# A change to a kernel

A Trainium2 kernel in raw Bass. Each change is traced through the code before it is run; then its result is given, and at the end why.

## The inputs

From the reference program:

~~~python
D_MODEL = 1024
BATCH = 1
SEQ = 256
DEPTH = 1
DEC_BATCH = 8
DEC_SEQ = 1
PAST_LEN = 2048
PAGE_SIZE = 128
N_META = 16
CONV_WIDTH = 31
D_CONV = D_MODEL
N_RET_HEADS = 4
RET_DK = D_MODEL // N_RET_HEADS
RET_DV = 2 * RET_DK
D_QK = N_RET_HEADS * RET_DK
D_V = N_RET_HEADS * RET_DV
CHUNK = 128
ROPE_BASE = 10000.0
N_GROUPS = 4
EXPERTS_PER_GROUP = 4
N_EXPERTS = N_GROUPS * EXPERTS_PER_GROUP
TOP_K_INNER = 2
D_EXPERT = D_MODEL // 2
EPS = 1e-6
D_IN = 2 * D_CONV + 2 * D_QK + 2 * D_V + 2 * D_MODEL
kernel_name = 'hybrid_conv_retention_hmoe_step'
_drawn_inputs = setup_inputs
def setup_inputs(seed: int = 0) -> dict:
    key = jax.random.key(seed)
    ks = jax.random.split(key, 32)
    def nrm(k, shape, scale):
        return jax.random.normal(k, shape, jnp.float32) * scale
    L = DEPTH
    return {
        'x_prompt': nrm(ks[0], (BATCH, SEQ, D_MODEL), 1.0),
        'x_sample': nrm(ks[1], (DEC_BATCH, DEC_SEQ, D_MODEL), 1.0),
        'state_ret': nrm(ks[2], (L, DEC_BATCH, N_RET_HEADS, RET_DK, RET_DV), 0.5),
        'state_conv': nrm(ks[3], (L, DEC_BATCH, CONV_WIDTH - 1, D_CONV), 0.5),
        'meta_tokens': nrm(ks[4], (N_META, D_MODEL), 1.0),
        'norm_mix_g': 1.0 + nrm(ks[5], (L, D_MODEL), 0.02),
        'w_in': nrm(ks[6], (L, D_MODEL, D_IN), D_MODEL ** -0.5),
        'b_gates': nrm(ks[7], (L, 2 * D_MODEL), 0.02),
        'conv_w': nrm(ks[8], (L, CONV_WIDTH, D_CONV), CONV_WIDTH ** -0.5),
        'conv_b': nrm(ks[9], (L, D_CONV), 0.02),
        'conv_ln_g': 1.0 + nrm(ks[10], (L, D_CONV), 0.02),
        'conv_ln_b': nrm(ks[11], (L, D_CONV), 0.02),
        'w_conv_out': nrm(ks[12], (L, D_CONV, D_MODEL), D_CONV ** -0.5),
        'ret_gn_g': 1.0 + nrm(ks[13], (L, D_V), 0.02),
        'w_ret_out': nrm(ks[14], (L, D_V, D_MODEL), D_V ** -0.5),
        'w_o': nrm(ks[15], (L, D_MODEL, D_MODEL), D_MODEL ** -0.5),
        'norm_ffn_g': 1.0 + nrm(ks[16], (L, D_MODEL), 0.02),
        'w_coarse': nrm(ks[17], (L, D_MODEL, N_GROUPS), D_MODEL ** -0.5),
        'b_coarse': nrm(ks[18], (L, N_GROUPS), 0.01),
        'w_fine': nrm(ks[19], (L, D_MODEL, N_EXPERTS), D_MODEL ** -0.5),
        'b_fine': nrm(ks[20], (L, N_EXPERTS), 0.01),
        'w_gate_e': nrm(ks[21], (L, N_EXPERTS, D_MODEL, D_EXPERT), D_MODEL ** -0.5),
        'w_up_e': nrm(ks[22], (L, N_EXPERTS, D_MODEL, D_EXPERT), D_MODEL ** -0.5),
        'w_down_e': nrm(ks[23], (L, N_EXPERTS, D_EXPERT, D_MODEL), D_EXPERT ** -0.5),
        'norm_final_g': 1.0 + nrm(ks[24], (D_MODEL,), 0.02),
    }
def setup_inputs(seed=0):
    import zlib
    import numpy as np
    out = dict(_drawn_inputs(seed))
    spreads = {}
    factors = {'b_gates': 8.0,
     'conv_ln_g': 19.187,
     'conv_ln_b': 18.75,
     'ret_gn_g': 21.54,
     'b_coarse': 22.365,
     'b_fine': 31.529,
     'norm_final_g': 7.822,
     'norm_ffn_g': 5.113}
    for name, (base, spread) in spreads.items():
        noise = np.random.default_rng([zlib.crc32(name.encode()), seed]).standard_normal(out[name].shape)
        drawn = base * np.exp(spread * noise) if base else spread * noise
        out[name] = __import__('jax').numpy.asarray(drawn.astype(out[name].dtype))
    for name, factor in factors.items():
        out[name] = (out[name] * factor).astype(out[name].dtype)
    return out
~~~

## The kernel

This version passes the check below. Parts that the changes do not touch are left out, as marked.

~~~python
import concourse.bass as bass
from concourse import mybir
from contextlib import ExitStack
import numpy as np
D = 1024
KT = D // 128
SEQ, NMETA, NSAMP = 256, 16, 8
TP = NMETA + SEQ
T = TP + NSAMP
TOKENS = [(0, 128), (128, 128), (256, T - 256)]
ARRIVAL = (0, 2, 1)
NH, DK, DV = 4, 256, 512
# ... lines 13 to 16 left out
NE, NG, DE = 16, 4, 512
# ... lines 18 to 20 left out
CAP = 128
N = T - NMETA
MT = [(0, 128), (128, 128), (256, N - 256)]
OUT = slice(NMETA, T)
ROUNDS = -(-N // CAP)
BANKS = 7
WS = 3
# ... lines 28 to 30 left out
ABSENT = 2048
LAST = (NE - 2, NE - 1)
PAR = {}
# ... lines 34 to 36 left out
    PAR[_name] = _n
# ... lines 38 to 49 left out
def laid_out_vectors(inputs):
    A = {n: np.asarray(a) for n, a in inputs.items()}
# ... lines 52 to 55 left out
    rows = [A[n].reshape(-1, 128) for n in ("norm_mix_g", "b_gates", "conv_b", "conv_ln_g", "conv_ln_b", "ret_gn_g",
# ... lines 57 to 61 left out
    put("br", np.tile(np.concatenate([A["b_coarse"][0], A["b_fine"][0]]), (128, 1)))
    return v
def laid_out_tokens(inputs):
    A = {n: np.asarray(inputs[n]) for n in ("meta_tokens", "x_prompt", "x_sample")}
    return np.concatenate([A["meta_tokens"], A["x_prompt"][0], A["x_sample"][:, 0]], 0)
# ... lines 67 to 73 stand in the diff
    c[:, 0:128] = i[:, None] < i[None, :]
# ... lines 75 to 84 stand in the diff
    def put(name, a):
        at, k = CON[name]
        c[:, at:at + k] = a
# ... lines 88 to 97 left out
    for tt, (t0, n) in enumerate(TOKENS):
# ... lines 99 to 113 left out
NMIX = len(UNITS)
NCM = NMIX // 2
EXPERT_CHUNKS = []
# ... lines 117 to 121 left out
NCE = len(EXPERT_CHUNKS)
CHUNK_AT = {_c: _k for _k, _c in enumerate(EXPERT_CHUNKS)}
UNIT = {_u: _w for _w, _u in enumerate(UNITS)}
FIRST = {}
# ... lines 126 to 135 left out
def raw_slot(c):
    return c % WS if c < NCM else (c - NCM + WS) % RS
# ... lines 138 to 157 left out
        elif s in ("cout", "wo"):
            at = u[1] * 128
            piece = A["w_conv_out" if s == "cout" else "w_o"][0][:, at:at + 256]
        elif s in ("g", "u"):
# ... lines 162 to 169 left out
FINAL = [(0, 0), (1, 0), (2, 0), (0, 1), (1, 1), (2, 1)]
def _tiles():
    add = TILES.append
    for f in range(KT):
        add((("xt", f), "D"))
    for w in range(NMIX):
        u = UNITS[w]
        s, i = u
        if s == "ret":
            if i % 2:
# ... lines 180 to 188 stand in the diff
        if STEP0 <= w < STEP0 + STEPS:
            k = w - STEP0
            if 4 <= k <= 16 and k % 4 == 0:
# ... lines 192 to 219 left out
    for tt in range(3):
# ... lines 221 to 264 left out
def build(nc, A, W, L, H2, YD, C, C2, O):
# ... lines 266 to 268 left out
    with ctx:
        def sb(name, shape, dt=f32):
            return ctx.enter_context(nc.sbuf_tensor(name, shape, dt))
        def sem(name):
            return ctx.enter_context(nc.semaphore(name))
        con = sb("con", [128, NCON])
        vec = sb("vec", [128, NVEC])
        ssq = sb("ssq", [128, 3])
        std = sb("std", [128, 3])
        warm = sb("warm", [1, 8])
        xT = sb("xT", [128, KT, N])
        raw = [sb(f"raw{i}", [128, 2048]) for i in range(WS)]
        w_hi = sb("w_hi", [128, WS, 1024], f32r)
# ... lines 282 to 288 stand in the diff
        rs2 = sb("rs2", [128, 3])
        pick = sb("pick", [80, NSAMP], f32r)
        P_two = sb("P_two", [80, 16], f32r)
        wrg = sb("wrg", [128, KT, 20])
        mixer = [("v_0", [128, 3, DV], f32), ("P", [128, 432], f32), ("v_3", [128, 3, DV], f32), ("k_tok", [128, 2, DK], f32), ("k_two", [80, DK], f32r),
                 ("v_1", [128, 3, DV], f32), ("v_2", [128, 3, DV], f32), ("v_two", [80, 2, DV], f32r), ("osb", [128, DV], f32)]
        with ExitStack() as mx:
            def mo(sets):
                out, most = {}, 0
                for s in sets:
                    size = 0
                    with ExitStack() as inner:
                        for n, shape, dt in s:
                            out[n] = inner.enter_context(nc.sbuf_tensor(n, shape, dt))
                            size += -(-int(np.prod(shape[1:])) * 4 // 32) * 32
                    most = max(most, size)
                mx.enter_context(nc.sbuf_tensor(f"hold_{s[0][0]}", [128, most // 4], f32))
                return out
# ... lines 307 to 313 stand in the diff
                     [("xs_tok", [128, 3, D], f32)],
                     [("c_hi", [128, KT, T], f32r), ("c_lo", [128, KT, T], f32r)]])
            R4 = mo([[("conv", [128, KT, T], f32)]])
            R5 = mo([[("S_ring", [128, 4, 2, DV], f32)], [("ln_sq", [128, KT, T], f32)]])
# ... lines 318 to 324 left out
        with ExitStack() as me:
            def mt(name, shape, dt=f32):
                return me.enter_context(nc.sbuf_tensor(name, shape, dt))
            def room(names, size):
                used = sum(-(-int(np.prod(t.shape[1:])) * 4 // 32) * 32 for t in names)
                assert used <= size, (used, size)
                if used < size:
                    mt(f"room_{names[0].name}", [128, (size - used) // 4])
            hs = KT * T * 4 * 2
# ... lines 334 to 340 stand in the diff
            ring_hi, ring_lo = [None] * ES, [None] * ES
            ring_hi[3], ring_lo[3] = mt("ring_hi3", [128, 2048], f32r), mt("ring_lo3", [128, 2048], f32r)
            room(early + [x_hi, x_lo, ring_hi[3], ring_lo[3]], hs + ET * T * 4 * 2)
# ... lines 344 to 348 left out
            xk = mt("xk", [128, 3, D])
            mcon = mt("mcon", [128, NMCON])
            Y = mt("Y", [128, 2, D])
# ... lines 352 to 355 left out
            pl = mt("pl", [128, 2, 3])
            count_r = mt("count_r", [128, 256], f32r)
        with ExitStack() as me:
            h2 = me.enter_context(nc.sbuf_tensor("h2", [128, 3, D], f32))
# ... lines 360 to 372 stand in the diff
        S_more = xT[:, :, :].rearrange("p k n -> p (k n)")[:, 0:4 * DV].rearrange("p (s a e) -> p s a e", s=2, a=2)
        qk, gsq, rot, S_five = R6["qk"], R6["gsq"], R7["rot"], R7["S_five"]
# ... lines 375 to 383 left out
        eps = cst("eps")
# ... lines 385 to 387 left out
        par, br = vect("par"), vect("br")
        cw = vect("cw").rearrange("p (f t) -> p f t", f=KT)
        wr = vect("wr").rearrange("p (k n) -> p k n", k=KT)
        x_in = [sem(f"x_in{i}") for i in range(3)]
        ident_in, con_in, vec_in, sc_in, xT_in = (sem(n) for n in ("ident_in", "con_in", "vec_in", "sc_in", "xT_in"))
        ones_ready = sem("ones_ready")
        table_ready, std0_ready, xs_ready = sem("table_ready"), sem("std0_ready"), sem("xs_ready")
        raw_in = [sem(f"raw_in{i}") for i in range(RS)]
        S_in = [sem(f"S_in{i}") for i in range(SLOTS)]
        S_stored = [sem(f"S_stored{i}") for i in range(SLOTS)]
        pick_ready, two_clear, vhi_ready, vlo_ready = sem("pick_ready"), sem("two_clear"), sem("vhi_ready"), sem("vlo_ready")
        phi_ready, plo_ready = sem("phi_ready"), sem("plo_ready")
        Sp_stored = [sem(f"Sp_stored{i}") for i in range(2)]
        rows_stored, y_stored = sem("rows_stored"), sem("y_stored")
        hi_ready, lo_ready = sem("hi_ready"), sem("lo_ready")
        tile_ready = sem("tile_ready")
# ... lines 404 to 410 stand in the diff
        cc_ready, csq_ready, cz_ready, chi_ready, clo_ready, csig_ready = (sem(n) for n in ("cc_ready", "csq_ready", "cz_ready", "chi_ready", "clo_ready", "csig_ready"))
        conv_step, osb_ready, rot_ready, x2_ready = sem("conv_step"), sem("osb_ready"), sem("rot_ready"), sem("x2_ready")
        ex_ready, d_ready, member_ready, pos_ready = (sem(n) for n in ("ex_ready", "d_ready", "member_ready", "pos_ready"))
        ssq_ready, std2_ready, wrg_ready, h2_ready, A_ready = (sem(n) for n in (
            "ssq_ready", "std2_ready", "wrg_ready", "h2_ready", "A_ready"))
        idx_ready, half_used, xhi_ready, aThi_ready = (sem(n) for n in ("idx_ready", "half_used", "xhi_ready", "aThi_ready"))
        chunk_hi, chunk_lo = sem("chunk_hi"), sem("chunk_lo")
        h2_out, mcon_in, g_in, zero_ready, count_ready = (sem(n) for n in ("h2_out", "mcon_in", "g_in", "zero_ready", "count_ready"))
# ... lines 419 to 425 stand in the diff
        fin_half, fin_y, fin_ssq, fin_std, fin_h = (sem(n) for n in ("fin_half", "fin_y", "fin_ssq", "fin_std", "fin_h"))
        def state(n):
# ... lines 428 to 432 left out
        def bank(name):
            return banks[TILE[name][0] % BANKS]
        def seen(e, name):
            e.wait_ge(tile_ready, TILE[name][0] + 1)
        def evacuated(e, name):
            _, f, k = TILE[name]
            if f == "F":
                e.wait_ge(fin_y, 6)
            else:
                e.wait_ge({"A": act_freed, "D": dve_freed, "K": klo_ready, "L": ylo_last}[f], k)
# ... lines 443 to 470 left out
        def scattered(rd):
            return 16 * (rd * NE // 2 - (1 if rd else 0))
# ... lines 473 to 486 left out
        def _(sp):
            for tt in ARRIVAL:
                t0, nt = TOKENS[tt]
                sp.dma_start(x_tok[0:nt, tt, :], L["tokens"][t0:t0 + nt]).then_inc(x_in[tt], 16)
            def load_weights(c):
                before = RAW_BEFORE[c]
                if before is None and c >= NCM:
                    sp.wait_ge(clo_ready, KT)
                elif before is not None:
                    if before < NCM:
                        sp.wait_ge(lo_ready, 2 * before + 2)
                    else:
                        sp.wait_ge(chunk_lo, before - NCM + 1)
                src = W[c if c < NCM else NCM + (c - NCM) % NCE]
                sp.dma_start(raw[raw_slot(c)][:, :], src).then_inc(raw_in[raw_slot(c)], 16)
            for c in range(NCM + RS + 2):
                load_weights(c)
            for tt, (t0, nt) in enumerate(MT):
                sp.wait_ge(h2_ready, 4 + tt)
                sp.dma_start(H2[t0:t0 + nt, :], h2[0:nt, tt, :]).then_inc(h2_out, 16)
            for c in range(NCM + RS + 2, NCM + NCE):
                load_weights(c)
# ... lines 509 to 518 stand in the diff
                for c in range(NCM + r * NCE, NCM + (r + 1) * NCE):
                    load_weights(c)
                rows_back(r)
            later_rounds(sp, fullest(sp), more)
            seen(sp, ("xp", NE - 1, 1, 0))
            sp.dma_start(gf_b, L["norm_final"]).then_inc(gf_in, 16)
            for tt in range(3):
                sp.wait_ge(fin_h, 2 * tt + 2)
                if tt == 2:
                    sp.dma_start(O["y_sample"][:, 0, :], xk[0:8, 2, :]).then_inc(y_stored, 16)
                else:
                    sp.dma_start(O["y_prompt"][0, tt * 128:(tt + 1) * 128], xk[:, tt, :]).then_inc(y_stored, 16)
            sp.wait_ge(y_stored, 16 * 3)
            all_stored(sp)
            for i in range(2):
                sp.wait_ge(Sp_stored[i], 16 * NH)
        @block.gpsimd
        def _(pool):
# ... lines 537 to 540 left out
            def load(n):
                h, b = n // 8, n % 8
                src = A["state_ret"][0, b, h].rearrange("(t p) e -> p t e", p=128)
                pool.dma_start(state(n)[:, :, :], src).then_inc(S_in[n % SLOTS], 16)
# ... lines 545 to 577 left out
            pool.dma_start(mcon[:, :], C2).then_inc(mcon_in, 16)
            pool.dma_start(g_b, L["norm_ffn"]).then_inc(g_in, 16)
            for i in range(2):
# ... lines 581 to 605 stand in the diff
                pool.wait_ge(idx_ready, rd + 1)
                for e in range(2):
                    gather(e, rd)
                for e in range(NE + 2):
                    if e + 2 < NE:
                        seen(pool, ("xp", e, 1, rd))
                        gather(e + 2, rd)
# ... lines 613 to 630 stand in the diff
            n = {"chain": 0}
            def link(ins):
                n["chain"] += 1
                ins.then_inc(act_chain, 1)
                act.wait_ge(act_chain, n["chain"])
# ... lines 636 to 643 left out
            def hi_chunk(k):
                c = NCM + k
                act.wait_ge(raw_in[raw_slot(c)], 16 * RAW_COUNT[c])
# ... lines 647 to 649 left out
            def squares(half):
                for tt, (t0, nt) in enumerate(MT):
                    seen(act, ("xk", half, tt))
                    n_sq = 3 * half + tt
                    if n_sq >= 2:
                        act.wait_ge(ssq_ready, n_sq - 1)
                    if n_sq == 0:
                        act.wait_ge(g_in, 16)
                    act.activation(Y[0:nt, 1, 512 * (n_sq % 2):512 * (n_sq % 2) + 512], bank(("xk", half, tt))[0:nt, :], ACT.Square,
                                   accum_out=ssq2[0:nt, tt, half:half + 1]).then_inc(ssq_ready, 1)
            def free(ins):
                ins.then_inc(act_freed, 1)
            def scaled(n):
                act.wait_ge(S_in[n % SLOTS], 16 * (n // SLOTS + 1))
                v = state(n)[:, :, :].rearrange("p t e -> p (t e)")
                act.activation(v, v, ACT.Copy, scale=GAMMA[n // 8]).then_inc(S_scaled, 1)
# ... lines 666 to 670 left out
            for tt in ARRIVAL:
# ... lines 672 to 674 left out
                act.activation(std[0:nt, tt:tt + 1], ssq[0:nt, tt:tt + 1], ACT.Sqrt, scale=1.0 / D,
                               bias=eps[0:nt, :]).then_inc(std0_ready, 1)
# ... lines 677 to 679 left out
            for f in range(KT):
                seen(act, ("xt", f))
                act.activation(h_hi[:, f, :], bank(("xt", f))[:, 0:T], ACT.Copy,
                               scale=par[:, PAR["norm_mix"] + f:PAR["norm_mix"] + f + 1]).then_inc(hhi_ready, 1)
# ... lines 684 to 688 left out
            for w in range(NMIX):
# ... lines 690 to 709 left out
                if w > FIRST["cout"] and w < FIRST["cout"] + 8:
                    f = w - 1 - FIRST["cout"]
                    act.wait_ge(m_ready, f + 1)
                    act.activation(m_hi[:, f, OUT], yb[:, f, OUT], ACT.Copy).then_inc(mhi_ready, 1)
                if s in ("q", "k"):
# ... lines 715 to 719 left out
                    free(act.activation(qk[:, p % 2, i % 2, cols], bank(("m", w))[:, cols], ACT.Copy,
                                        scale=1.0 if s == "q" else DK ** -0.5))
# ... lines 722 to 733 left out
                if s == "gret":
# ... lines 735 to 738 left out
                    free(act.activation(sg[:, g % 2, OUT], bank(("m", w))[:, OUT], ACT.Silu))
                if s == "ret" and i % 2 == 1:
                    seen(act, ("m", w))
                    if i == 1:
# ... lines 743 to 753 stand in the diff
                                        bias=par[:, PAR["b_gates"] + i:PAR["b_gates"] + 1 + i]))
                if w == FIRST["q"]:
                    act.wait_ge(con_in, 16)
                if FIRST["v"] < w <= FIRST["v"] + 16:
# ... lines 758 to 762 left out
                if STEP0 <= w < STEP0 + STEPS:
# ... lines 764 to 775 left out
                    if k < 16 and k % 4 == 0:
                        h = k // 4
                        for tt in range(2):
                            seen(act, ("kt", h, 0))
                            ins = act.activation(k_tok[:, tt, :], bank(("kt", h, 0))[:, tt * DK:tt * DK + DK], ACT.Copy,
                                                 scale=kdecay[:, tt, h:h + 1])
                        free(ins)
                        seen(act, ("kt", h, 1))
                        for q in (32, 0):
                            act.activation(k_two[q:q + 16, :], bank(("kt", h, 1))[0:16, 0:DK], ACT.Copy,
                                           scale=kdecay[0:16, 2, h:h + 1]).then_inc(khi_ready, 1)
# ... lines 787 to 884 left out
            def experts_act(rd):
# ... lines 886 to 894 left out
                for e in range(NE + 1):
# ... lines 896 to 916 left out
                    if e > 0:
                        for j in range(2):
                            ahead()
                            y, w_s = bank(("dn", e - 1, j, rd))[:, :], wslot[:, 0, e - 1:e]
                            if rd == 0 and e - 1 in LAST:
                                seen(act, ("dn", e - 1, j, rd))
                                act.activation(x_hi[:, (e - 1) % 2, 4 * j:4 * j + 4, :].rearrange("p k c -> p (k c)"), y, ACT.Copy,
                                               scale=w_s).then_inc(yhi_last, 1)
                                continue
                            if j == 0 and g >= 3:
                                act.wait_ge(y_out[(e - 1) % 2], 16 * ((g - 1) // 2 - (1 if rd else 0)))
                            seen(act, ("dn", e - 1, j, rd))
                            free(act.activation(Y[:, (e - 1) % 2, j * 512:(j + 1) * 512], y, ACT.Copy, scale=w_s))
            def again(rd):
                experts_act(rd)
                act.wait_ge(sum_done, 3 * rd)
            count = fullest(act)
# ... lines 934 to 951 stand in the diff
            def link(ins):
                n["chain"] += 1
                ins.then_inc(dve_chain, 1)
                dve.wait_ge(dve_chain, n["chain"])
            def free(ins):
                ins.then_inc(dve_freed, 1)
# ... lines 958 to 962 left out
            def lo_chunk(k):
                dve.wait_ge(chunk_hi, k + 1)
                dve.tensor_tensor(ring_view(ring_lo, k), raw[raw_slot(NCM + k)][:, :].rearrange("p (k n) -> p k n", k=4),
                                  ring_view(ring_hi, k).bitcast(f32), ALU.subtract).then_inc(chunk_lo, 1)
# ... lines 967 to 969 left out
                    free(dve.tensor_copy(xk[0:nt, tt, half * 512:(half + 1) * 512], bank(("xk", half, tt))[0:nt, :]))
            def gained(half, tt):
                nt, sl = MT[tt][1], slice(512 * half, 512 * half + 512)
                src = bank(("xk", 1, tt))[0:nt, :] if half else xk[0:nt, tt, sl]
                if half:
                    dve.wait_ge(ssq_ready, 4 + tt)
                dve.tensor_tensor(h2[0:nt, tt, sl], src, g_b[0:nt, sl], ALU.mult).then_inc(h2_ready, 1)
            def halved(src):
                n = KT
                while n > 1:
                    n //= 2
                    ins = dve.tensor_tensor(ln_sq[:, 0:n, OUT], src[:, 0:n, OUT], src[:, n:2 * n, OUT], ALU.add)
                    src = ln_sq
# ... lines 983 to 989 left out
            def conv_steps(k):
                for _ in range(k):
# ... lines 992 to 999 left out
                    out, src = conv[:, f, NMETA:TP], u[:, f, NMETA + t:t + TP]
# ... lines 1001 to 1029 left out
            for w in range(NMIX):
                s, i = UNITS[w]
                if w == FIRST["wo"]:
                    dve.wait_ge(mhi_ready, KT)
                    dve.tensor_tensor(m_lo[:, KT - 1, OUT], yb[:, KT - 1, OUT], m_hi[:, KT - 1, OUT].bitcast(f32), ALU.subtract).then_inc(mlo_ready, 1)
# ... lines 1035 to 1038 left out
                if w > FIRST["cout"] and w < FIRST["cout"] + 8:
                    f = w - 1 - FIRST["cout"]
                    dve.wait_ge(mhi_ready, f + 1)
                    dve.tensor_tensor(m_lo[:, f, OUT], yb[:, f, OUT], m_hi[:, f, OUT].bitcast(f32), ALU.subtract).then_inc(mlo_ready, 1)
# ... lines 1043 to 1054 left out
                if s == "glu_a":
                    evacuated(dve, ("m", w - 2))
                    seen(dve, ("m", w))
                    free(dve.tensor_tensor(u[:, i, PAD:UW], bank(("m", w))[:, 0:T], sg[:, i % 2, :], ALU.mult))
                    n["u"] = 2 * (i // 2) - 1 if i % 2 == 0 else i
                if s == "gret":
                    evacuated(dve, ("m", w))
# ... lines 1062 to 1076 stand in the diff
                        dve.wait_ge(xT_in, 16)
                    seen(dve, ("m", w))
                    free(dve.tensor_tensor(xT[:, i, :], bank(("m", w))[:, 0:N], xT[:, i, :], ALU.add))
# ... lines 1080 to 1234 left out
            dve.tensor_tensor(ex, L4, v1.broadcast_to([128, 3, 4]), ALU.subtract).then_inc(ex_ready, 1)
# ... lines 1236 to 1263 left out
            dve.tensor_reduce(out=dd, in_=m2, axis=AX.X, op=ALU.add).then_inc(d_ready, 1)
            after(f, first)
            f = step(dve.tensor_tensor(grouped(o_all), grouped(tmp), of_group(high), ALU.is_equal))
            after(f)
            f = step(dve.tensor_tensor(grouped(o2), grouped(o_all), of_group(og), ALU.mult))
# ... lines 1269 to 1279 stand in the diff
            for c in range(2):
                dve.tensor_tensor(prod[:, c, 0:2, :], psrc[:, 0:2, :], o12[:, c, 0:2, :], ALU.mult)
                ins = dve.tensor_tensor(prod[0:8, c, 2, :], psrc[0:8, 2, :], o12[0:8, c, 2, :], ALU.mult)
            link(ins)
            link(dve.tensor_reduce(out=posc[:, :, :], in_=prod[:, :, :, :], axis=AX.X, op=ALU.add))
            iota = mcon[:, MCON["iota"]:MCON["iota"] + CAP]
            def places(rd):
                if rd:
                    for i in range(2):
                        dve.wait_ge(y_out[i], scattered(rd))
                    link(dve.tensor_scalar(posc[:, :, :], posc[:, :, :], -float(CAP), None, ALU.add))
                dve.tensor_tensor(A_[:, :, :, :].rearrange("p c t s -> p (c t) s"), iota.rearrange("p (a s) -> p a s", a=1).broadcast_to([128, 6, CAP]),
                                  posc[:, :, :].rearrange("p c (t a) -> p (c t) a", a=1).broadcast_to([128, 6, CAP]), ALU.is_equal).then_inc(A_ready, 1)
                if rd == 0:
                    for tt, (_, nt) in enumerate(MT):
                        dve.scalar_tensor_tensor(out=pl[0:nt, :, tt], in0=psrc[0:nt, tt, LAST[0]:NE], scalar=1.0,
# ... lines 1296 to 1302 stand in the diff
            def slot_weights(rd):
                seen(dve, ("ws", rd))
                free(dve.tensor_copy(wslot[:, :, :].rearrange("p v e -> p (v e)"), bank(("ws", rd))[:, 0:2 * NE]))
            places(0)
            evacuated(dve, ("pos",))
            dve.tensor_copy(most_i[:, :], most[:, 0:1]).then_inc(pos_ready, 1)
# ... lines 1309 to 1324 left out
            dve.tensor_tensor(Q[:, :, :, :].rearrange("p e t s -> p (e t) s"), iota.rearrange("p (a s) -> p a s", a=1).broadcast_to([128, 6, CAP]),
                              pl[:, :, :].rearrange("p e (t a) -> p (e t) a", a=1).broadcast_to([128, 6, CAP]), ALU.is_equal).then_inc(q_ready, 1)
# ... lines 1327 to 1378 left out
            def y_low(e, j):
                evacuated(dve, ("ws", 0))
                dve.wait_ge(yhi_last, 2 * (e - LAST[0]) + j + 1)
                sl = slice(4 * j, 4 * j + 4)
                b = bank(("dn", e, j, 0))
                ins = dve.scalar_tensor_tensor(out=x_lo[:, e % 2, sl, :].rearrange("p k c -> p (k c)"), in0=b[:, :], scalar=wslot[:, 0, e:e + 1],
# ... lines 1385 to 1397 stand in the diff
                dve.wait_ge(fin_ready, n)
                sl = slice(512 * j, 512 * j + 512)
                dve.tensor_tensor(xk[0:nt, tt, sl], xk[0:nt, tt, sl], b[0:nt, :], ALU.add).then_inc(fin_y, 1)
            def again(rd):
                experts_dve(rd)
# ... lines 1403 to 1411 stand in the diff
                dve.reciprocal(rs2[0:nt, tt:tt + 1], rs2[0:nt, tt:tt + 1]).then_inc(fin_h, 1)
                dve.wait_ge(fin_h, 2 * n + 1)
                dve.scalar_tensor_tensor(out=xk[0:nt, tt, :], in0=xk[0:nt, tt, :], scalar=rs2[0:nt, tt:tt + 1], in1=gf_b[0:nt, :],
                                         op0=ALU.mult, op1=ALU.mult).then_inc(fin_h, 1)
            count = fullest(dve)
            experts_dve(0)
            y_low(LAST[0], 1)
# ... lines 1419 to 1425 stand in the diff
            dve.wait_ge(gf_in, 16)
            for tt in range(3):
                scaled(tt, tt)
        @block.tensor
        def _(pe):
# ... lines 1431 to 1460 left out
            for f in range(KT):
                b = opened(("xt", f))
                for n_tt, tt in enumerate(ARRIVAL):
                    t0, nt = TOKENS[tt]
# ... lines 1465 to 1657 left out
            turn_over(4)
            def find(rd):
                pe.wait_ge(A_ready, rd + 1)
# ... lines 1661 to 1667 stand in the diff
                pe.wait_ge(vw_ready, 1)
                b = opened(("ws", rd))
                for c in range(2):
                    for tt, (_, nt) in enumerate(MT):
# ... lines 1672 to 1681 left out
            def last_part(i, tt, j):
                t0, nt = MT[tt]
# ... lines 1684 to 1696 left out
            def stream(out, chunk, rd, xh, xl, first, last):
                k = rd * NCE + CHUNK_AT[chunk]
                pe.wait_ge(chunk_lo, k + 1)
# ... lines 1700 to 1770 left out
def kernel(**inputs):
# ... lines 1772 to 1779 left out
    W = nc.dram_tensor("weights", w.shape, _mybir.dt.from_np(w.dtype), kind="ExternalInput").ap()
    for name in _INS:
        a = _np.ascontiguousarray(inputs[name])
        arrays[f"in_{name}"] = a
        A[name] = nc.dram_tensor(f"in_{name}", a.shape, _mybir.dt.from_np(a.dtype), kind="ExternalInput").ap()
# ... lines 1785 to 1795 left out
    C = nc.dram_tensor("constants", c.shape, _mybir.dt.from_np(c.dtype), kind="ExternalInput").ap()
    for name, shape in _OUTS:
        O[name] = nc.dram_tensor(f"out_{name}", shape, _mybir.dt.float32, kind="ExternalOutput").ap()
    c2 = moe_constants()
# ... lines 1800 to 1806 stand in the diff
~~~

## The check

Each version is built for the chip and then run in the instruction-level simulator with its race detector on. The run must end, and the outputs must be finite and agree with the reference within bounds. A version can fail by a data race, a semaphore race, a deadlock, NaN or inf, wrong values, a read of memory that it has not written, or a refusal by the build. The simulator fills memory that was never written with NaN and refuses most reads of bytes that still belong to an earlier tile.

## Change 1, to the kernel above

~~~diff
--- before.py
+++ after.py
@@ -67,7 +67,7 @@
 def by_feature(a):
     return np.ascontiguousarray(a.T.reshape(KT, 128, -1).transpose(1, 0, 2))
 MCON = {"before": 0, "ones": 128, "iota": 256, "rank4": 384, "rank16": 388, "rows": 404}
-NMCON = 404 + 18
+NMCON = 404 + 3
 def moe_constants():
     c = np.ones((128, NMCON), np.float32)
     i = np.arange(128)
@@ -75,10 +75,7 @@
     c[:, 256:384] = i[None, :]
     c[:, 384:388] = np.arange(4, 0, -1)
     c[:, 388:404] = np.arange(16, 0, -1)
-    t = i[:, None] + 128 * np.arange(3)[None, :]
-    for choice in range(2):
-        c[:, 404 + 6 * choice:407 + 6 * choice] = t - ABSENT
-        c[:, 407 + 6 * choice:410 + 6 * choice] = 2 * t + choice - ABSENT
+    c[:, 404:407] = i[:, None] + 128 * np.arange(3)[None, :] - ABSENT
     return c
 def constants():
     c = np.zeros((128, NCON), np.float32)
@@ -180,9 +177,9 @@
                 add((("m", w), "A"))
         elif s in ("q", "k", "v", "glu_b"):
             add((("m", w), "A"))
-        elif s in ("gate_b", "glu_a", "cout", "wo"):
+        elif s in ("glu_a", "cout", "wo"):
             add((("m", w), "D"))
-        elif s in ("gate_a", "gret"):
+        elif s in ("gate_b", "gate_a", "gret"):
             add((("m", w), "A"))
         if FIRST["v"] < w <= FIRST["v"] + 16:
             add((("vt", w - 1 - FIRST["v"]), "A"))
@@ -282,7 +279,7 @@
         w_lo = sb("w_lo", [128, WS, 1024], f32r)
         sg = sb("sg", [128, 2, T])
         rstd = sb("rstd", [128, T])
-        idx = sb("idx", [128, 2 * NE], mybir.dt.int32)
+        idx = sb("idx", [128, NE], mybir.dt.int32)
         most_i = sb("most_i", [128, 1], mybir.dt.int32)
         wts = sb("wts", [128, 2, 3])
         ssq2 = sb("ssq2", [128, 3, 2])
@@ -307,7 +304,8 @@
             RH = mo([[("h_hi", [128, KT, T], f32r), ("h_lo", [128, KT, T], f32r)]])
             R1 = mo([mixer, [("x_tok", [128, 3, D], f32)],
                      [("on_hi", [128, ET, T], f32r), ("on_lo", [128, ET, T], f32r)],
-                     [("m_hi", [128, KT, T], f32r), ("m_lo", [128, KT, T], f32r)]])
+                     [("m_hi", [128, KT, T], f32r), ("m_lo", [128, KT, T], f32r)],
+                     [("gb", [128, KT, T], f32)]])
             R2 = mo([[("oT", [128, ET, T], f32)], [("stT", [128, KT, 240], f32)],
                      [("yb", [128, KT, T], f32), ("ga", [128, KT, T], f32)]])
             R3 = mo([[("qT", [128, KT, T], f32), ("kT", [128, KT, T], f32)],
@@ -334,7 +332,7 @@
             early = [mt("t_f", [128, 2, DE]), mt("sgm", [128, 2, DE]), mt("aT_hi", [128, 4, CAP], f32r),
                      mt("aT_lo", [128, 4, CAP], f32r), mt("lg", [128, 3, 20]),
                      mt("lg0", [128, 3, 20]), mt("rt", [128, 3, 64]), mt("o12", [128, 2, 3, NE]), mt("member", [128, 3, NE], f32r),
-                     mt("prod", [128, 2, 3, NE]), mt("V_", [128, 2, 3, 2, NE], f32r), mt("posc", [128, 2, 3]), mt("most", [128, 2]), mt("A_", [128, 2, 3, CAP], f32r)]
+                     mt("prod", [128, 2, 3, NE]), mt("V_", [128, 2, 3, NE], f32r), mt("posc", [128, 2, 3]), mt("most", [128, 2]), mt("A_", [128, 2, 3, CAP], f32r)]
             n_early = sum(-(-int(np.prod(t.shape[1:])) * 4 // 32) * 32 for t in early)
             t_f, sgm, aT_hi, aT_lo, lg, lg0, rt, o12, member, prod, V_, posc, most, A_ = early
             x_hi, x_lo = mt("x_hi", [128, 2, KT, CAP], f32r), mt("x_lo", [128, 2, KT, CAP], f32r)
@@ -360,13 +358,14 @@
         YY_CHUNKS = (NCE - 5, NCE - 4, NCE - 3)
         yy = [None] * 3
         for n, tt in enumerate((2, 0, 1)):
-            yy[tt] = raw[raw_slot(NCM + YY_CHUNKS[n])][:, :].rearrange("p (c d) -> p c d", c=2)
+            yy[tt] = raw[raw_slot(NCM + YY_CHUNKS[n])][:, 0:D]
         ring_hi[2], ring_lo[2] = w_hi[:, 1:3, :].rearrange("p a n -> p (a n)"), w_lo[:, 1:3, :].rearrange("p a n -> p (a n)")
         g_b, gf_b = Y[:, 0, :], xg[:, 0, :]
         h_hi, h_lo = RH["h_hi"], RH["h_lo"]
         v_tok, k_tok, k_two, P, osb, v_two = [R1[f"v_{h}"] for h in range(NH)], R1["k_tok"], R1["k_two"], R1["P"], R1["osb"], R1["v_two"]
         x_tok, xs_tok = R1["x_tok"], R3["xs_tok"]
         on_hi, on_lo, m_hi, m_lo = R1["on_hi"], R1["on_lo"], R1["m_hi"], R1["m_lo"]
+        gb = R1["gb"]
         oT, stT, yb, ga = R2["oT"], R2["stT"], R2["yb"], R2["ga"]
         qT, kT, c_hi, c_lo = R3["qT"], R3["kT"], R3["c_hi"], R3["c_lo"]
         conv, S_ring, ln_sq = R4["conv"], R5["S_ring"], R5["ln_sq"]
@@ -404,7 +403,7 @@
         act_freed, dve_freed = sem("act_freed"), sem("dve_freed")
         act_chain, dve_chain = sem("act_chain"), sem("dve_chain")
         S_used, S_scaled = sem("S_used"), sem("S_scaled")
-        sig_ready, sq_ready, h_ready, hhi_ready, hlo_ready = (sem(n) for n in ("sig_ready", "sq_ready", "h_ready", "hhi_ready", "hlo_ready"))
+        gb_used, sq_ready, h_ready, hhi_ready, hlo_ready = (sem(n) for n in ("gb_used", "sq_ready", "h_ready", "hhi_ready", "hlo_ready"))
         qk_ready, qm_ready, oc_ready, osq_ready, std_ready = (sem(n) for n in ("qk_ready", "qm_ready", "oc_ready", "osq_ready", "std_ready"))
         y_ready, yhi_ready, ylo_ready = sem("y_ready"), sem("yhi_ready"), sem("ylo_ready")
         m_ready, mhi_ready, mlo_ready = sem("m_ready"), sem("mhi_ready"), sem("mlo_ready")
@@ -419,7 +418,7 @@
         xg_in = [sem(f"xg_in{i}") for i in range(2)]
         y_out = [sem(f"y_out{i}") for i in range(2)]
         yy_in = [sem(f"yy_in{i}") for i in range(3)]
-        row_added = [sem(f"row_added{i}") for i in range(3)]
+        rows_out = sem("rows_out")
         gf_in, csum_ready, csamp_done, ga_ready, cdev_ready, khi_ready, klo_ready = sem("gf_in"), sem("csum_ready"), sem("csamp_done"), sem("ga_ready"), sem("cdev_ready"), sem("khi_ready"), sem("klo_ready")
         zeroed, vw_ready, q_ready, yhi_last, ylo_last, fin_ready, sum_done = (sem(n) for n in (
             "zeroed", "vw_ready", "q_ready", "yhi_last", "ylo_last", "fin_ready", "sum_done"))
@@ -509,10 +508,12 @@
             def rows_back(rd):
                 for i in range(2):
                     sp.wait_ge(y_out[i], scattered(rd + 1))
-                for tt in (2, 0, 1):
-                    t0, nt = MT[tt]
-                    sp.wait_ge(chunk_lo, NCE * rd + NCE)
-                    sp.dma_start(yy[tt][0:nt, :, :], YD[2 * t0:2 * (t0 + nt), :].rearrange("(t c) d -> t c d", c=2)).then_inc(yy_in[tt], 16)
+                for tt, (t0, nt) in enumerate(MT):
+                    if rd:
+                        sp.wait_ge(chunk_lo, NCE * (rd + 1))
+                    sp.dma_start(yy[tt][0:nt, :] if rd else xk[0:nt, tt, :], YD[t0:t0 + nt, :]).then_inc(yy_in[tt], 16)
+            sp.wait_ge(rows_out, 16 * 3)
+            rows_back(0)
             def more(r):
                 if r > 1:
                     sp.wait_ge(sum_done, 3 * (r - 1))
@@ -581,25 +582,31 @@
                 pool.memset(xg[:, i, :], 0.0).then_inc(zero_ready, 1)
             def clear_rows(rd):
                 pool.wait_ge(zero_ready, 2 * rd + 2)
-                for i in range(0, 2 * N, CAP):
-                    k = min(CAP, 2 * N - i)
+                for i in range(0, N, CAP):
+                    k = min(CAP, N - i)
                     pool.dma_start(YD[i:i + k, :], xg[0:k, (i // CAP) % 2, :]).then_inc(zeroed, 16)
-                pool.wait_ge(zeroed, 16 * -(-2 * N // CAP) * (rd + 1))
-            clear_rows(0)
+                pool.wait_ge(zeroed, 16 * -(-N // CAP) * rd)
             pool.wait_ge(h2_out, 16 * 3)
+            for tt, (t0, nt) in enumerate(MT):
+                evacuated(pool, ("xk", 0, tt))
+                evacuated(pool, ("xk", 1, tt))
+                pool.dma_start(YD[t0:t0 + nt, :], xk[0:nt, tt, :]).then_inc(rows_out, 16)
             def gather(e, rd):
                 pool.indirect_dma_start(xg[:, e % 2, :], None, H2, bass.IndirectOffsetOnAxis(ap=idx[:, e:e + 1], axis=0),
                                         bounds_check=N - 1, oob_is_err=False).then_inc(xg_in[e % 2], 16)
             def scatter(e, rd):
                 evacuated(pool, ("dn", e, 1, rd))
-                pool.indirect_dma_start(YD, bass.IndirectOffsetOnAxis(ap=idx[:, NE + e:NE + e + 1], axis=0), Y[:, e % 2, :], None,
-                                        bounds_check=2 * N - 1, oob_is_err=False).then_inc(y_out[e % 2], 16)
+                if e:
+                    pool.wait_ge(y_out[(e - 1) % 2], scattered(rd) * (rd > 0) + 16 * ((e - 1) // 2 + 1))
+                elif not rd:
+                    pool.wait_ge(rows_out, 16 * 3)
+                pool.indirect_dma_start(YD, bass.IndirectOffsetOnAxis(ap=idx[:, e:e + 1], axis=0), Y[:, e % 2, :], None,
+                                        bounds_check=N - 1, oob_is_err=False, compute_op=ALU.add).then_inc(y_out[e % 2], 16)
             def experts_pool(rd):
                 if rd:
                     seen(pool, ("xp", NE - 1, 1, rd - 1))
                     for tt in range(3):
-                        if rd > 1:
-                            pool.wait_ge(yy_in[tt], 16 * (rd - 1))
+                        pool.wait_ge(yy_in[tt], 16 * rd)
                     for i in range(2):
                         pool.memset(xg[:, i, :], 0.0).then_inc(zero_ready, 1)
                     clear_rows(rd)
@@ -613,18 +620,6 @@
                     if e >= 2 and (rd or e - 2 not in LAST):
                         scatter(e - 2, rd)
             experts_pool(0)
-            for i in range(2):
-                pool.wait_ge(y_out[i], scattered(1))
-            evacuated(pool, ("xk", 0, 2))
-            evacuated(pool, ("xk", 1, 2))
-            for choice in range(2):
-                for tt, (t0, nt) in enumerate(MT):
-                    if choice:
-                        pool.wait_ge(row_added[tt], 16)
-                    src = YD[2 * t0:2 * (t0 + nt), :].rearrange("(t c) d -> t c d", c=2)[:, choice, :]
-                    pool.dma_start(xk[0:nt, tt, :], src, accum_op=ALU.add).then_inc(row_added[tt], 16)
-            for tt in range(3):
-                pool.wait_ge(row_added[tt], 32)
             later_rounds(pool, fullest(pool), experts_pool)
         @block.scalar
         def _(act):
@@ -743,11 +738,9 @@
                         act.wait_ge(ylo_ready, ET)
                     free(act.activation(yb[:, i // 2, OUT], bank(("m", w))[:, OUT], ACT.Copy))
                 if s == "gate_b":
-                    if i >= 2:
-                        evacuated(act, ("m", w - 2))
                     seen(act, ("m", w))
-                    act.activation(sg[:, i % 2, OUT], bank(("m", w))[:, OUT], ACT.Sigmoid,
-                                   bias=par[:, PAR["b_gates"] + 8 + i:PAR["b_gates"] + 9 + i]).then_inc(sig_ready, 1)
+                    free(act.activation(gb[:, i, OUT], bank(("m", w))[:, OUT], ACT.Sigmoid,
+                                        bias=par[:, PAR["b_gates"] + 8 + i:PAR["b_gates"] + 9 + i]))
                 if s == "gate_a":
                     seen(act, ("m", w))
                     free(act.activation(ga[:, i, OUT], bank(("m", w))[:, OUT], ACT.Identity,
@@ -934,18 +927,23 @@
             experts_act(0)
             later_rounds(act, count, again)
             act.activation(warm[:, 4:5], eps[0:1, :], ACT.Sqrt)
-            for k, (tt, j) in enumerate(FINAL):
+            def square(k, out, src, total):
+                act.wait_ge(fin_y, k)
+                act.activation(out, src, ACT.Square, accum_out=total).then_inc(fin_ssq, 1)
+            def root(n_sq, tt, total, bias):
                 nt = MT[tt][1]
-                act.wait_ge(fin_y, k + 1)
-                act.activation(yy[tt][0:nt, j, 0:512], xk[0:nt, tt, 512 * j:512 * j + 512], ACT.Square,
-                               accum_out=ssq2[0:nt, tt, j:j + 1]).then_inc(fin_ssq, 1)
-                act.wait_ge(fin_ssq, k + 1)
-                if j == 0:
-                    act.activation(ssq[0:nt, tt:tt + 1], ssq2[0:nt, tt, 0:1], ACT.Identity, scale=1.0 / D, bias=eps[0:nt, :]).then_inc(fin_half, 1)
-                else:
-                    act.wait_ge(fin_half, tt + 1)
-                    act.activation(rs2[0:nt, tt:tt + 1], ssq2[0:nt, tt, 1:2], ACT.Sqrt, scale=1.0 / D,
-                                   bias=ssq[0:nt, tt:tt + 1]).then_inc(fin_std, 1)
+                act.wait_ge(fin_ssq, n_sq)
+                act.activation(rs2[0:nt, tt:tt + 1], total, ACT.Sqrt, scale=1.0 / D, bias=bias).then_inc(fin_std, 1)
+            for tt in range(2):
+                square(tt + 1, yy[tt][:, 0:512], xk[:, tt, 0:512], ssq2[:, tt, 0:1])
+                act.wait_ge(fin_ssq, tt + 1)
+                act.activation(ssq[:, tt:tt + 1], ssq2[:, tt, 0:1], ACT.Identity, scale=1.0 / D, bias=eps).then_inc(fin_half, 1)
+            for tt in range(2):
+                square(tt + 4, yy[tt][:, 512:1024], xk[:, tt, 512:1024], ssq2[:, tt, 1:2])
+                act.wait_ge(fin_half, tt + 1)
+                root(tt + 3, tt, ssq2[:, tt, 1:2], ssq[:, tt:tt + 1])
+            square(6, yy[2][0:8, :], xk[0:8, 2, :], ssq2[0:8, 2, 0:1])
+            root(5, 2, ssq2[0:8, 2, 0:1], eps[0:8, :])
         @block.vector
         def _(dve):
             n = {"chain": 0, "conv": 0, "u": -1}
@@ -1062,15 +1060,14 @@
                     g = par[:, PAR["gn_g"] + i:PAR["gn_g"] + i + 1]
                     dve.scalar_tensor_tensor(out=oT[:, i, OUT], in0=oT[:, i, OUT], scalar=g, in1=sg[:, i % 2, OUT],
                                              op0=ALU.mult, op1=ALU.mult).then_inc(y_ready, 1)
-                if s == "gate_b":
-                    evacuated(dve, ("m", FIRST["ret"] + 2 * i + 1))
-                    dve.wait_ge(sig_ready, i + 1)
-                    free(dve.tensor_tensor(yb[:, i, OUT], yb[:, i, OUT], sg[:, i % 2, OUT], ALU.mult))
                 if s == "cout":
+                    evacuated(dve, ("m", FIRST["gate_b"] + i))
+                    dve.tensor_tensor(yb[:, i, OUT], yb[:, i, OUT], gb[:, i, OUT], ALU.mult).then_inc(gb_used, 1)
                     seen(dve, ("m", w))
                     dve.wait_ge(ga_ready, 1)
                     free(dve.tensor_tensor(ga[:, i, OUT], bank(("m", w))[:, OUT], ga[:, i, OUT], ALU.mult))
                     evacuated(dve, ("m", w))
+                    dve.wait_ge(gb_used, i + 1)
                     dve.tensor_tensor(yb[:, i, OUT], yb[:, i, OUT], ga[:, i, OUT], ALU.add).then_inc(m_ready, 1)
                 if s == "wo":
                     if i == 0:
@@ -1269,11 +1266,9 @@
             after(f)
             dve.tensor_tensor(member[:, :, :], o1, o2, ALU.add).then_inc(member_ready, 1)
             gained(1, 2)
-            rows = mcon[:, MCON["rows"]:MCON["rows"] + 12].rearrange("p (c v t) -> p c v t", c=2, v=2)
+            rows = mcon[:, MCON["rows"]:MCON["rows"] + 3].rearrange("p (t a) -> p t a", a=1).broadcast_to([128, 3, NE])
             for c in range(2):
-                for v in range(2):
-                    dve.tensor_tensor(V_[:, c, :, v, :], o12[:, c, :, :],
-                                      rows[:, c, v, :].rearrange("p (t a) -> p t a", a=1).broadcast_to([128, 3, NE]), ALU.mult)
+                dve.tensor_tensor(V_[:, c, :, :], o12[:, c, :, :], rows, ALU.mult)
             seen(dve, ("pos",))
             b = bank(("pos",))
             psrc = b[:, 0:3 * NE].rearrange("p (t e) -> p t e", t=3)
@@ -1296,7 +1291,7 @@
                                                  in1=member.bitcast(f32)[0:nt, tt, LAST[0]:NE], op0=ALU.add, op1=ALU.mult)
                     free(dve.tensor_reduce(out=most[:, 0:1], in_=b[:, 3 * NE:4 * NE], axis=AX.X, op=ALU.max))
                 seen(dve, ("idx", rd))
-                ins = dve.tensor_scalar(idx[:, :], bank(("idx", rd))[:, 0:2 * NE], float(ABSENT), None, ALU.add)
+                ins = dve.tensor_scalar(idx[:, :], bank(("idx", rd))[:, 0:NE], float(ABSENT), None, ALU.add)
                 ins.then_inc(idx_ready, 1)
                 dve.wait_ge(idx_ready, rd + 1)
                 free(dve.memset(most[:, 1:2], 0.0))
@@ -1385,13 +1380,10 @@
                                                in1=x_hi[:, e % 2, sl, :].rearrange("p k c -> p (k c)").bitcast(f32),
                                                op0=ALU.mult, op1=ALU.subtract)
                 ins.then_inc(ylo_last, 1)
-            def row_sum(rd, tt, part):
+            def row_sum(rd, tt):
                 nt = MT[tt][1]
-                if part == 0:
-                    dve.wait_ge(yy_in[tt], 16 * rd)
-                    link(dve.tensor_tensor(yy[tt][0:nt, 0, :], yy[tt][0:nt, 0, :], yy[tt][0:nt, 1, :], ALU.add))
-                else:
-                    dve.tensor_tensor(xk[0:nt, tt, :], xk[0:nt, tt, :], yy[tt][0:nt, 0, :], ALU.add).then_inc(sum_done, 1)
+                dve.wait_ge(yy_in[tt], 16 * (rd + 1))
+                dve.tensor_tensor(xk[0:nt, tt, :], xk[0:nt, tt, :], yy[tt][0:nt, :], ALU.add).then_inc(sum_done, 1)
             def last_added(n, tt, j):
                 nt = MT[tt][1]
                 b = o_samp if (tt, j) == (2, 1) else bank(("fin", tt, j))
@@ -1403,9 +1395,8 @@
                 dve.wait_ge(fin_y, 6)
                 if rd > 1:
                     dve.wait_ge(sum_done, 3 * (rd - 1))
-                for tt in (2, 0, 1):
-                    row_sum(rd, tt, 0)
-                    row_sum(rd, tt, 1)
+                for tt in range(3):
+                    row_sum(rd, tt)
             def scaled(n, tt):
                 nt = MT[tt][1]
                 dve.wait_ge(fin_std, n + 1)
@@ -1419,7 +1410,7 @@
             y_low(LAST[1], 0)
             y_low(LAST[1], 1)
             for tt in range(3):
-                dve.wait_ge(row_added[tt], 32)
+                dve.wait_ge(yy_in[tt], 16)
             for k, (tt, j) in enumerate(FINAL):
                 last_added(k + 1, tt, j)
             later_rounds(dve, count, again)
@@ -1661,7 +1652,7 @@
                 b = opened(("idx", rd))
                 for c in range(2):
                     for tt, (_, nt) in enumerate(MT):
-                        ins = pe.matmul(b[:, 0:2 * NE], A_[0:nt, c, tt, :], V_[0:nt, c, tt, :, :].rearrange("p v e -> p (v e)"),
+                        ins = pe.matmul(b[:, 0:NE], A_[0:nt, c, tt, :], V_[0:nt, c, tt, :],
                                         start=c == 0 and tt == 0, stop=c == 1 and tt == 2)
                 done(ins)
             def weigh(rd):
@@ -1800,7 +1791,7 @@
     arrays["moe_constants"] = c2
     C2 = nc.dram_tensor("moe_constants", c2.shape, _mybir.dt.from_np(c2.dtype), kind="ExternalInput").ap()
     H2 = nc.dram_tensor("h2_rows", (N, D), _mybir.dt.float32).ap()
-    YD = nc.dram_tensor("y_rows", (2 * N, D), _mybir.dt.float32).ap()
+    YD = nc.dram_tensor("y_rows", (N, D), _mybir.dt.float32).ap()
     build(nc, A, W, L, H2, YD, C, C2, O)
     r = _run(nc, [arrays], core_ids=[0])
     return tuple(r.results[0][f"out_{name}"] for name, _ in _OUTS)
~~~

### Trace

1. Inventory, in the diff's order.
- `NMCON` 422 to 407; the `rows` constants become three columns of `t - ABSENT`.
- `gate_b` tiles move from flag D to A. `idx` becomes 16 columns.
- New `gb` [128, KT, T] as another R1 set. `V_` loses its v axis. `yy[tt]` becomes [128, 1024] of a raw slot.
- `sig_ready` becomes `gb_used`; `row_added` becomes `rows_out`.
- SP gets `rows_back(0)` into `xk`.
- Pool: `clear_rows(0)` goes, three stores `xk` to `YD` come, scatter adds in DRAM in a chain, and the accumulating loads go.
- ACT: the `gate_b` body and final norm are rewritten. DVE: `cout` multiplies by `gb`; `V_`, idx, `row_sum` and the yy waits change. PE: 16-column idx matmul. `YD` becomes (N, D).

2. Constants and indices. `c[:, 404:407]` has width 3 and NMCON is 407, so it fits. A filled slot gives (t - 2048) + 2048 = t, from 0 to 263. An empty slot gives 0 + 2048, above `bounds_check=N - 1` = 263, and is dropped. One `idx[:, e:e+1]` now serves gather and scatter, since both H2 and YD have N rows. Matmul, bank read and `idx` are all 16 columns wide.

3. Bytes of `early`. The old sum is 18432 and `V_` falls from 768 to 384, giving 18048. Then `x_hi` spans 18048 to 26240, `x_lo` ends at 34432, `ring_hi3` at 42624 and `ring_lo3` at 50816, under 17920 + 35840 = 53760. `room` fills the rest. The tiles in the omitted lines after it are not shown.

4. Does `gb` hit live bytes? It starts where `on_hi` and `m_hi` start, with the same row T. The old DVE code waited at `gate_b` i for ret tile 2i+1, which with 7 banks is only possible if the ret block precedes gate_b. The PE is in program order, so `seen(act, ("m", w))` at gate_b means the reads of `on_hi` are over; the DVE's reads for `on_lo` are covered by `act.wait_ge(ylo_ready, ET)`. The first `m_hi[:, f]` write waits `m_ready` f+1, and DVE raises that only after `gb_used` f+1, which is the read of `gb[:, f]`. For f = 0, 3 and 7 the columns are the same plane, so planes still unread stay untouched.

5. Flags and counts. `free(act.activation(gb...` increments `act_freed` once per gate_b tile, in the place where `gate_a` does so, and the table entry is "A". The DVE free at gate_b is gone with its "D". In `cout`, `evacuated(dve, ("m", FIRST["gate_b"] + i))` also implies the earlier ACT write of `yb`, since ACT frees ret first. The add waits both own products: `evacuated(dve, ("m", w))` and `gb_used` i+1. This place holds.

6. Store of `xk`. Pool waits both halves of each tile, then issues three DMAs, `rows_out` to 48. Scatter 0 waits 48. Scatter 1 waits `y_out[0]` >= 16; scatter 2 waits `y_out[1]` >= 16; scatter 3 waits `y_out[0]` >= 32; scatter 13 waits `y_out[0]` >= 16 * 7 = 112. So no two accumulates overlap, as the Trainium skill's DMA page demands of accumulating DMAs. Tokens within one expert are unique.

7. Load back. SP waits `rows_out` 48 and `y_out[i]` >= `scattered(1)` = 16 * 7 = 112 for both parities: experts 0 to 13 are seven each. It then writes `xk`. The earlier DVE reads of `xk` in `gained(0, tt)` precede `h2_ready` 6, which SP already waited for. DVE waits `yy_in[tt]` 16 before `last_added`. For round 1 the targets are 32, `zeroed` 48 and `scattered(1)` plus steps, and they agree.

8. Final norm. `fin_ssq` runs 1, 2 (first halves), 3, 4 (second halves), 5 (samples). Roots wait 3, 4, 5. `fin_y` waits are 1, 2, 4, 5, 6, matching FINAL's order. `fin_std` is raised for tt 0, 1, 2, which is what `scaled(tt, tt)` waits. The sample square takes [8, 1024] into `yy[2][0:8, :]`, the same shape.

9. The removed `clear_rows(0)`. Which waits went with it? It held `pool.wait_ge(zero_ready, 2 * rd + 2)`, hence `zero_ready` >= 2, and the wait on `zeroed`. What stays ahead of round 0 is:
`pool.memset(xg[:, i, :], 0.0).then_inc(zero_ready, 1)` twice, then `h2_out`, the `xk` evacuations, the three stores, and in `experts_pool(0)` only `pool.wait_ge(idx_ready, rd + 1)`. The `if rd:` body is skipped. Then `gather(0, 0)` writes `xg[:, 0, :]` by DMA and `gather(1, 0)` writes `xg[:, 1, :]`.

10. Is memset before gather ordered some other way? `h2_out` comes from SP after DVE's `h2_ready`; the evacuations are DVE's for `("xk", 0, tt)` and ACT's for `("xk", 1, tt)`; `idx_ready` is DVE's. None of the printed producers waits `zero_ready`. The stores signal `rows_out`, which Pool does not wait for before the gathers, and they do not touch xg. Program order on Pool remains. The Trainium skill's GPSIMD page says completion gates only what waits on the instruction's semaphore, and does not hold back the next Pool instruction. A DMA's data moves on other engines, so issue after the memset is not issue after its completion. Both write the same `xg` bytes, and a late memset would zero gathered rows. In time the memset is far earlier, so values would come out right; a detector that follows semaphores still sees two unordered writes. The PE's later reads of the zeroed slots lose the same edge, unless an omitted PE line waits `zero_ready`.

11. Could the old reads of `zeroed` matter elsewhere? In round 0 YD is now fully written by the stores, rows 0 to 263, so nothing unwritten is accumulated onto.

12. Weighing. Indexing, `gb` aliasing, scatter chaining and final counts close. The single open place is xg: memset against the round-0 gather, with the only printed wait on `zero_ready` now reached from round 1 on. It stands on every schedule if the detector does not take Pool program order as completion before its own DMA. The forecast is a data race on `xg`; the remaining doubt is that allowance and the omitted lines.

Verdict before the run: it fails with a data race (chance of passing: 42 in 100).

### Result

The version failed with a data race.

~~~text
RaceCondition: Single-core race (core 0)
WRITE(xg) without proper synchronization with prior op WRITE(xg) which is Pool instruction #84, but this WRITE is only synchronized with Pool instructions through #4. The current op is SDMA packets on SWDGE queue 0 (qPoolDynamic) engines 0,1,2,3,4,5,6,7,8,9,10,11,12,13,14,15 (#82 on engine 0).
Prior Instruction I-987 :  PL Memset out=[dt.float32@xg_set:[[2048, 128], [1, 1024]]] mode=Const constant=0  update:S[zero_ready]++1
Current Instruction I-1002 :  PL DMACopy out=[dt.float32@xg_set:[[2048, 128], [1, 1024]]] in=[dt.float32@h2_rows_set:[[1024, 264], [1, 1024]], dt.int32@idx_set:[[16, 128], [1, 1]], R[Pool_val_263_1000]] queue=qPoolDynamic mode=Copy oob_is_err=False cce_op=AluOpType.bypass single_packet=False ant_dge_precooked=False  update:S[xg_in0]+=16
~~~

## Trying a fix

Steps 9 and 10 found this. The earlier write, I-987, is the `xg` memset that raises `zero_ready`; the current one, I-1002, is a gather from `h2_rows` on `xg_in0`. Pool is #84 there and known only through #4. Round 0 has to wait for `zero_ready` 2, which covers both `xg` halves.

~~~diff
--- before.py
+++ after.py
@@ -587,4 +587,5 @@
                     pool.dma_start(YD[i:i + k, :], xg[0:k, (i // CAP) % 2, :]).then_inc(zeroed, 16)
                 pool.wait_ge(zeroed, 16 * -(-N // CAP) * rd)
+            pool.wait_ge(zero_ready, 2)
             pool.wait_ge(h2_out, 16 * 3)
             for tt, (t0, nt) in enumerate(MT):
~~~

The two memsets, which raise `zero_ready` to exactly 2, stand ahead of the wait on Pool, so the wait cannot hang and both gathers become ordered after them; PE inherits that order through `xg_in`. Round 1 still waits for 4. No count or space moves. The risk is a second fault that the early stop hid: the chained adding scatters, the load back into `xk`, or the new final norm. Their printed counts agree, which makes a pass likely. Chance of passing: 80 in 100.

The patched version passed the check.

The run confirms the repair: with `pool.wait_ge(zero_ready, 2)` in place the version passes, so the early stop hid no second fault that this check finds; it was not run on a chip. The patch cures the fault and keeps the whole change. The `xk` stores, which do not touch `xg`, now also stand behind this wait. A place just before the round-0 gathers would spare them. That PE inherits the order through `xg_in` rests on left-out lines.

## Why change 1 failed

A wait orders a later access only after the increments that it counts and what is already ordered before them. The Trainium skill's GPSIMD page says that completion gates what waits on the semaphore, not the next Pool instruction. Before the change, the round-0 call of `clear_rows` executed the wait on `zero_ready` and so protected both halves of `xg`.

On a chip, several waits separate the memset from the gather, and whether a late zero could land over gathered rows is unclear; not run.

The trace in hindsight. The forecast was right, and by the real cause. Steps 9 and 10 decided it, and both hold: the first lists the waits removed with `clear_rows(0)`, the second tests each remaining wait for an edge from the memset. Recounted and correct: 18432 and 18048 bytes, 53760 for the region, 112 for `scattered(1)`, 48 for `zeroed` in round 1, and the `fin_ssq` values 3, 4, 5.

Step 4 infers the unit order from the old DVE wait, and step 10 leaves the PE's lines open; both rest on left-out code. The result settles step 12's doubt: the detector does not take Pool issue order as completion before Pool's own DMA. The patched version keeps the `gb` alias and the accumulating scatters, and passes with them.

To carry over. When a helper call is removed because its data work is no longer needed, list every semaphore wait inside it and check which later accesses relied on it. Here the later access is a Pool-issued DMA write over a buffer that a Pool memset wrote.
